# A change to a kernel

A Trainium2 kernel in raw Bass. Each change is traced through the code before it is run; then its result is given, and at the end why.

## The inputs

From the reference program:

~~~python
D_MODEL = 1024
BATCH = 1
SEQ = 256
DEPTH = 2
N_MIXERS = 3
BLOCK = 128
RMS_EPS = 1e-6
SWA_HEADS = 16
SWA_KV_HEADS = 2
SWA_HEAD_DIM = 64
SWA_WINDOW = 128
REL_BUCKETS = 32
REL_MAX_DIST = 128
SB_HEADS = 16
SB_HEAD_DIM = 64
MLA_HEADS = 16
MLA_NOPE_DIM = 64
MLA_ROPE_DIM = 32
MLA_V_DIM = 64
MLA_Q_RANK = 384
MLA_KV_RANK = 256
ROPE_THETA = 10000.0
FFN_DIM = 2816
N_EXPERTS = 8
TOP_K = 2
EXPERT_DIM = 3584
kernel_name = 'hybrid_swa_stickbreak_mla_moe_trunk'
_drawn_inputs = setup_inputs
def setup_inputs(seed: int = 0) -> dict:
    key = jax.random.key(seed)
    ks = jax.random.split(key, 24)
    f32 = jnp.float32
    nA, nB, nC = _n_layers_of(0), _n_layers_of(1), _n_layers_of(2)
    n_dense, n_moe = len(range(0, DEPTH, 2)), len(range(1, DEPTH, 2))
    def w(k, shape, fan_in):
        return jax.random.normal(k, shape, f32) * (fan_in ** -0.5)
    def gain(k, shape):
        return 1.0 + 0.02 * jax.random.normal(k, shape, f32)
    qkv_a = (SWA_HEADS + 2 * SWA_KV_HEADS) * SWA_HEAD_DIM
    mla_down = MLA_Q_RANK + MLA_KV_RANK + MLA_ROPE_DIM
    return {
        'x': jax.random.normal(ks[0], (BATCH, SEQ, D_MODEL), f32),
        'rel_bias': 0.5 * jax.random.normal(ks[1], (REL_BUCKETS, SWA_HEADS), f32),
        'attn_norm': gain(ks[2], (DEPTH, D_MODEL)),
        'ffn_norm': gain(ks[3], (DEPTH, D_MODEL)),
        'final_norm': gain(ks[4], (D_MODEL,)),
        'swa_w_qkv': w(ks[5], (nA, D_MODEL, qkv_a), D_MODEL),
        'swa_b_qkv': 0.02 * jax.random.normal(ks[6], (nA, qkv_a), f32),
        'swa_sinks': 0.5 * jax.random.normal(ks[7], (nA, SWA_HEADS), f32),
        'swa_w_o': w(ks[8], (nA, SWA_HEADS * SWA_HEAD_DIM, D_MODEL), SWA_HEADS * SWA_HEAD_DIM),
        'sb_w_qkv': w(ks[9], (nB, D_MODEL, 3 * SB_HEADS * SB_HEAD_DIM), D_MODEL),
        'sb_w_o': w(ks[10], (nB, SB_HEADS * SB_HEAD_DIM, D_MODEL), SB_HEADS * SB_HEAD_DIM),
        'mla_w_down': w(ks[11], (nC, D_MODEL, mla_down), D_MODEL),
        'mla_q_norm': gain(ks[12], (nC, MLA_Q_RANK)),
        'mla_w_uq': w(ks[13], (nC, MLA_Q_RANK, MLA_HEADS * (MLA_NOPE_DIM + MLA_ROPE_DIM)), MLA_Q_RANK),
        'mla_kv_norm': gain(ks[14], (nC, MLA_KV_RANK)),
        'mla_w_ukv': w(ks[15], (nC, MLA_KV_RANK, MLA_HEADS * (MLA_NOPE_DIM + MLA_V_DIM)), MLA_KV_RANK),
        'mla_w_o': w(ks[16], (nC, MLA_HEADS * MLA_V_DIM, D_MODEL), MLA_HEADS * MLA_V_DIM),
        'ffn_w_gate': w(ks[17], (n_dense, D_MODEL, FFN_DIM), D_MODEL),
        'ffn_w_up': w(ks[18], (n_dense, D_MODEL, FFN_DIM), D_MODEL),
        'ffn_w_down': w(ks[19], (n_dense, FFN_DIM, D_MODEL), FFN_DIM),
        'moe_router': w(ks[20], (n_moe, D_MODEL, N_EXPERTS), D_MODEL),
        'moe_w_gate': w(ks[21], (n_moe, N_EXPERTS, D_MODEL, EXPERT_DIM), D_MODEL),
        'moe_w_up': w(ks[22], (n_moe, N_EXPERTS, D_MODEL, EXPERT_DIM), D_MODEL),
        'moe_w_down': w(ks[23], (n_moe, N_EXPERTS, EXPERT_DIM, D_MODEL), EXPERT_DIM),
    }
def setup_inputs(seed=0):
    import zlib
    import numpy as np
    out = dict(_drawn_inputs(seed))
    spreads = {}
    factors = {'final_norm': 2.872, 'swa_sinks': 5.349}
    for name, (base, spread) in spreads.items():
        noise = np.random.default_rng([zlib.crc32(name.encode()), seed]).standard_normal(out[name].shape)
        drawn = base * np.exp(spread * noise) if base else spread * noise
        out[name] = __import__('jax').numpy.asarray(drawn.astype(out[name].dtype))
    for name, factor in factors.items():
        out[name] = (out[name] * factor).astype(out[name].dtype)
    return out
~~~

## The kernel

This version passes the check below. Parts that the changes do not touch are left out, as marked.

~~~python
from contextlib import ExitStack
import numpy as np
import concourse.bass as bass
from concourse import mybir
F32 = mybir.dt.float32
F32R = mybir.dt.float32r
I32 = mybir.dt.int32
U32 = mybir.dt.uint32
ALU = mybir.AluOpType
ACT = mybir.ActivationFunctionType
AX = mybir.AxisListType
P = 128
SEQ, D = 256, 1024
TB = SEQ // P
DT = D // P
HALF = 512
DH = D // HALF
# ... lines 18 to 21 left out
GROUP = 4
# ... lines 23 to 25 left out
E, EDIM = 8, 3584
BT = HALF // P
QUAD = 32
GROUPS = P // QUAD
CHUNKS = 3
CAP = CHUNKS * QUAD
SPAN = EDIM // GROUPS
# ... lines 33 to 35 left out
SPAN_TILES = SPAN // P
OUT = D // GROUPS
SLOTS = 8
SLOT = EDIM
LOADS = 2 * DT + 2 * GROUPS
LANDED = (16, 32, 48)
LIGHT = (1, 7)
LIGHT_CHUNKS = 2
LIGHT_CAP = LIGHT_CHUNKS * QUAD
HEAVY_BEFORE = E - len(LIGHT)
RANKS = [LIGHT.index(n) + HEAVY_BEFORE if n in LIGHT else n - sum(m < n for m in LIGHT) for n in range(E)]
PASSES = 1 + -(-(SEQ - LIGHT_CAP) // LIGHT_CAP)
assert LIGHT[-1] == E - 1
def chunks(i):
    return CHUNKS if isinstance(i, int) and i % E not in LIGHT else LIGHT_CHUNKS
def ahead_of(i, heavy, light):
    if isinstance(i, int):
        return sum(light if e in LIGHT else heavy for e in range(i))
# ... lines 54 to 61 stand in the diff
SOFT_TOP = 30.0
LATE = 3
NORMS = [("attn_norm", 0), ("ffn_norm", 0), ("attn_norm", 1), ("ffn_norm", 1), ("final_norm", None)]
NORM_ORDER = [(tb, dh) for dh in range(DH) for tb in range(TB)]
HALF_T = DT // 2
# ... lines 67 to 114 left out
C_IDENT, C_TRI, C_BEFORE, C_FLIP, C_IOTA = 0, P, 2 * P, 3 * P, 4 * P
C_DESC = C_IOTA + SEQ
C_TOKEN = C_DESC + E
C_SLOT = C_TOKEN + 3 * TB
# ... lines 119 to 132 left out
    for tb in range(TB):
# ... lines 134 to 155 left out
        self.at, self.fills, self.frees, self.next = {}, [0] * 8, [0] * 8, 0
    def use(self, key, bank=None, counted=True):
        if bank is None:
            bank = self.next
            self.next = (bank + 1) % 8
        self.at[key] = (bank, self.fills[bank], self.frees[bank])
        self.fills[bank] += 1
        self.frees[bank] += counted
LAST = H // GROUP - 1
def plan():
# ... lines 166 to 182 left out
        for t, bank in enumerate(banks):
# ... lines 184 to 194 left out
    for tb, bank in enumerate((4, 5)):
        u.use(("wo0", 0, tb), bank)
    u.use(("oT0", 1), 6)
    for tb, bank in enumerate((2, 7)):
# ... lines 199 to 204 left out
        for j, bank in enumerate(banks):
# ... lines 206 to 217 left out
    for tb in range(TB):
# ... lines 219 to 223 left out
    for j, bank in ((2, 6), (3, 2)):
# ... lines 225 to 234 left out
        for tb in range(TB):
# ... lines 236 to 239 left out
        for tb in range(TB):
            u.use(("wo1", dh, tb), (4, 5, 0, 1)[2 * dh + tb])
    transposed("xT", (2, 3, 6, 7))
    u.use("quad logits", 4)
    u.use("logits", 5)
    u.use("places", 0)
    u.use(("first gather", 0), 1)
    u.use(("first gather", 1), 5)
    u.use("first slots", 7)
    fills, frees = list(u.fills), list(u.frees)
    for kind in ("g", "u"):
        for b in range(2 * CHUNKS):
# ... lines 252 to 257 stand in the diff
    frees = [b - a for a, b in zip(frees, u.frees)]
    return u.at, fills, frees
USES, FILLS, FREES = plan()
SKIPPED = [(kind, b) for kind in ("g", "u") for b in range(2 * LIGHT_CHUNKS, 2 * CHUNKS)] + [("y", 1)]
# ... lines 262 to 268 stand in the diff
    def __init__(self, engine, sem):
        self.engine, self.sem, self.n, self.i, self.each = engine, sem, 0, None, 0
    def mark(self, instruction):
        instruction.then_inc(self.sem, 1)
# ... lines 273 to 275 left out
    def loop(self, i, first, each):
        self.i, self.each = i, each
        self.n -= first * each
# ... lines 279 to 283 left out
def build(nc, a):
    ctx = ExitStack()
    with ctx:
        def sb(name, shape, dt=F32):
            return ctx.enter_context(nc.sbuf_tensor(name, shape, dt))
        def sem(name):
            return ctx.enter_context(nc.semaphore(name))
# ... lines 291 to 332 left out
        item_expert = sb("item_expert", [P, E], I32)
        pcol = sb("pcol", [P, TB, 1])
        top = sb("top", [P, TB, E])
        top_at = sb("top_at", [P, TB, E], U32)
        token = sb("token", [P, TB, 3])
        next_slots = sb("next_slots", [P, 3])
# ... lines 339 to 346 stand in the diff
        split_size = 2 * SPLIT * unit_size
        input_size = 2 * DT * SEQ
        with nc.sbuf_tensor("split_area", [P, split_size + input_size + 6 * HALF], F32R) as split_area:
            pass
# ... lines 351 to 367 left out
        before = consts[:, C_BEFORE:C_BEFORE + P]
        flip = consts[:, C_FLIP:C_FLIP + P]
        iota = consts[:, C_IOTA:C_IOTA + SEQ]
# ... lines 371 to 414 left out
        act_up = work[:, 0:CHUNKS * SPAN].rearrange("p (c f) -> p c f", c=CHUNKS)
        w0 = CHUNKS * SPAN
        place = work[:, w0:w0 + TB * CAP].rearrange("p (t s) -> p t s", t=TB)
        w0 += TB * CAP
        x_gained = [work[:, w0 + n * HALF:w0 + (n + 1) * HALF] for n in range(TB)]
        w0 = (SLOTS // 2) * SLOT
        gathered = late_area[:, w0:w0 + DT * CAP].rearrange("p (t s) -> p t s", t=DT)
        w0 = split_size + input_size
        hidden_turned = late_area[:, w0:w0 + CHUNKS * SPAN].rearrange("p (c f) -> p c f", c=CHUNKS)
        y_sb = qT[:, 0:CHUNKS, 0:OUT]
        h_rows = kv_area[:, 0:CHUNKS * OUT].rearrange("p (c n) -> p c n", c=CHUNKS)
        quad_logits = kv_area[:, D:D + SEQ]
        place_back = kv_area[:, D:D + CHUNKS * SEQ].rearrange("p (c s) -> p c s", c=CHUNKS)
        slot_rows = consts[:, C_SLOT:C_SLOT + CHUNKS]
        minus_slot_rows = consts[:, C_SLOT + CHUNKS:C_SLOT + 2 * CHUNKS]
# ... lines 430 to 440 stand in the diff
        hidden_ready = sem("hidden_ready")
        next_rows_ready = sem("next_rows_ready")
        gathered_ready = sem("gathered_ready")
        x_added = sem("x_added")
        place_back_ready = sem("place_back_ready")
# ... lines 446 to 452 left out
        psum_full = [sem(f"psum_full{n}") for n in range(8)]
        psum_free = [sem(f"psum_free{n}") for n in range(8)]
# ... lines 455 to 501 left out
        items_ready = sem("items_ready")
        order_ready = sem("order_ready")
        place_ready = sem("place_ready")
# ... lines 505 to 514 stand in the diff
        stored = sem("stored")
# ... lines 516 to 522 stand in the diff
        def filled(ins, key):
# ... lines 524 to 539 stand in the diff
                full(eng, key)
            else:
                eng.wait_ge(units_used, COUNTED[n])
        def load_used(eng, m, i):
            if m in LOAD_ENDS:
                full(eng, load_end(m, i), i)
            else:
                eng.wait_ge(loads_used, i * LOAD_COUNTED[-1] + LOAD_COUNTED[m])
# ... lines 548 to 558 left out
        def make_high_halves(act, n):
            r, c = n % RAW, narrow.get(n, HALF)
            act.wait_ge(raw_full[r], 16)
            for part, signal in ((0, half_high), (1, high_done)):
                tiles = slice(part * HALF_T // 2, (part + 1) * HALF_T // 2)
                nc.scalar.copy(high[n % SPLIT][:, tiles, 0:c], raw[r][:, tiles, 0:c]).then_inc(signal, 1)
        def make_low_halves(dve, n, halves):
            r, c = n % RAW, narrow.get(n, HALF)
            for part, made, signal in ((0, half_high, half_low), (1, high_done, low_done)):
                dve.wait_ge(made, halves if part == 0 else n + 1)
                tiles = slice(part * HALF_T // 2, (part + 1) * HALF_T // 2)
# ... lines 570 to 605 left out
        def _(sp):
            for tb in range(TB):
                sp.dma_start(x[:, tb, :], a["x"][0, tb * P:(tb + 1) * P, :]).then_inc(x_loaded[tb], 16)
            def load(n, dst, src):
                if n >= RAW:
                    sp.wait_ge(low_done, n - RAW + 1)
                sp.dma_start(dst, src).then_inc(raw_full[n % RAW], 16)
            def row_half(n, w, k, c0, c1):
                r0 = k * HALF_T * P
# ... lines 615 to 624 left out
            def quarters(n, w, c0):
                for k in range(2):
                    for dh in range(DH):
                        m, r0, lo = n + DH * k + dh, k * HALF_T * P, c0 + dh * HALF
                        load(m, raw[m % RAW][:, :, :],
                             w[r0:r0 + HALF_T * P, lo:lo + HALF].rearrange("(t p) n -> p t n", p=P))
            def rows(n, w, r0, r1):
# ... lines 632 to 637 left out
            sp.dma_start(consts[:, P:C_COLS], a["consts"][:, P:C_COLS]).then_inc(consts_loaded, 16)
            deep_half(AT["q0"] + 2, w, HALF)
            sp.wait_ge(rows_stored, 16)
            sp.dma_start(hankel,
                         bass.AP(bias_dram, 1, [[1, P], [2 * WINDOW, H], [1, WINDOW]])).then_inc(hankel_loaded, 16)
# ... lines 643 to 655 left out
            def slot_clear(m):
                if m < SLOTS // 2:
                    last = -(-(m + 1) * SLOT // unit_size)
                    sp.wait_ge(low_done, N_MOE - RAW + last)
                else:
                    full(sp, ("wo1", 0 if m == SLOTS // 2 else DH - 1, TB - 1))
            def expert_loads(e, i):
                for m in range(LOADS):
                    if m >= SLOTS:
                        load_used(sp, m - SLOTS, 0 if i is None else i)
                    elif i is None:
                        slot_clear(m)
                    else:
                        load_used(sp, m - SLOTS + LOADS, i - 1)
                    slot, arrived = slots[m % SLOTS], load_full[m % SLOTS]
                    if m < 2 * DT:
                        kind, t = ("gate", "up")[m // DT], m % DT
                        src = a["moe_w_" + kind][0][bass.ds(e, 1), t * P:(t + 1) * P, :].rearrange("o d f -> (o d) f")
                        sp.dma_start(slot, src).then_inc(arrived, 16)
                        continue
                    w = a["moe_w_down"][0][bass.ds(e, 1), :, :].rearrange("o (p r) d -> (o p) (r d)", p=P)
                    c0 = (m - 2 * DT) * SLOT
                    sp.dma_start(slot, w[:, c0:c0 + SLOT]).then_inc(arrived, 16)
            def expert_of(n):
                return sp.value_load(item_expert[0:1, n], min_val=0, max_val=E - 1)
            expert_loads(0, None)
            sp.wait_ge(order_ready, 1)
            for n in range(1, E):
                expert_loads(expert_of(slice(n, n + 1)), n)
            sp.wait_ge(items_ready, 1)
            items = sp.value_load(n_items[0:1, 0:1], min_val=E, max_val=PASSES * E)
            with sp.If(items > E):
# ... lines 688 to 696 stand in the diff
                        sp.wait_ge(half_scaled, 1)
                    else:
                        sp.wait_ge(h_ready, TB * GROUPS * (len(NORMS) - 1 - LATE) + DH * tb + dh + 1)
                    cols = slice(dh * HALF, (dh + 1) * HALF)
                    sp.dma_start(a["out"][0, tb * P:(tb + 1) * P, cols], h[:, tb, cols]).then_inc(stored, 16)
            sp.wait_ge(stored, 16 * TB * DH)
        @block.gpsimd
        def _(pool):
# ... lines 705 to 707 left out
            nc.gpsimd.affine_select(out=ident, in_=ones[:, :], compare_op=ALU.is_equal, fill=0.0, base=0, pattern=[[-1, P]],
                                    channel_multiplier=1).then_inc(ident_set, 1)
            nc.gpsimd.memset(minus_ones, -1.0).then_inc(ones_set, 1)
            taken(pool, "bias rows")
# ... lines 712 to 727 left out
            taken(pool, "columns")
# ... lines 729 to 733 left out
            nc.gpsimd.tensor_tensor(router[:, :, 0:E], router[:, :, 0:E],
                                    gains[3].unsqueeze(2).to_broadcast([P, DT, E]), ALU.mult).then_inc(router_ready, 1)
            for n in range(FT):
                pool.wait_ge(fail_ready, n + 1)
                if n >= 2:
                    for half in range(2):
                        full(pool, ("z", n - 2, half))
                nc.gpsimd.tensor_copy(fail_high[n % 2], soft[n % 2]).then_inc(fail_high_ready, 1)
# ... lines 742 to 749 stand in the diff
                for c in range(CHUNKS):
# ... lines 751 to 774 stand in the diff
            def load_gain(k):
                name, layer = NORMS[k]
                row = a[name].rearrange("(o d) -> o d", o=1) if layer is None else a[name][layer:layer + 1]
                if k > LATE:
                    act.wait_ge(h_ready, TB * GROUPS * (k - LATE))
# ... lines 780 to 784 left out
            def added(name):
                return lambda tb, dh: taken(act, (name, dh, tb))
# ... lines 787 to 809 left out
            def late_norm(k, name, unit, next_table, between=None):
                added = lambda tb, dh: taken(act, (name, dh, tb))
# ... lines 812 to 978 left out
            def routed_part(j):
                b = full(act, ("xT", j))
                freed(nc.scalar.copy(routed[:, 2 * j:2 * j + 2, :].rearrange("p t s -> p (t s)"), b), ("xT", j))
# ... lines 982 to 985 left out
            nc.scalar.activation(picks[:, 5, :], picks[:, 4, :], ACT.Exp).then_inc(gap_exp, 1)
            nc.scalar.preload_act_table(ACT.Silu)
            def item(i):
# ... lines 989 to 995 stand in the diff
                    p = full(act, ("y", 1), i)
                    freed(nc.scalar.copy(y_sb[:, 2, :], p[:, 0:OUT]), ("y", 1))
            b = full(act, ("first gather", 0))
            freed(nc.scalar.copy(gathered[:, 0:4, :], b[:, 0:4 * CAP].rearrange("p (t s) -> p t s", t=4)), ("first gather", 0))
            for n in range(E - 1):
                item(n)
            act.wait_ge(items_ready, 1)
            items = act.value_load(n_items[0:1, 0:1], min_val=E, max_val=PASSES * E)
            with act.Fori(E - 1, items) as i:
                item(i)
# ... lines 1006 to 1016 left out
        def _(dve):
# ... lines 1018 to 1024 left out
            def add_to_x(key, tb, dh, i=None, scale=None):
                b = full(dve, key, i)
                part = x[:, tb, dh * HALF:(dh + 1) * HALF]
                if scale is None:
                    ins = V.tensor_tensor(part, part, b, ALU.add)
                else:
                    ins = V.scalar_tensor_tensor(part, b, scale, part, ALU.mult, ALU.add)
                freed(ins, key)
# ... lines 1033 to 1036 left out
            def norm(k, name=None, unit=None):
# ... lines 1038 to 1047 left out
                def scaled(tb, quarters=range(GROUPS)):
                    for q in quarters:
                        rows, gain = [v.rearrange("p (t q f) -> p q t f", q=GROUPS, f=QUAD)[:, q, :, :]
                                      for v in (x[:, tb, :], gain_row[:, :])]
                        V.scalar_tensor_tensor(h[:, tb, q * OUT:(q + 1) * OUT].rearrange("p (t f) -> p t f", f=QUAD), rows,
                                               rstd[:, k, tb:tb + 1], gain, ALU.mult, ALU.mult).then_inc(h_ready, 1)
# ... lines 1054 to 1077 left out
            def input_part_low(name, j):
                inputs[0] += 1
                dve.wait_ge(input_high_ready, inputs[0])
                part = slice(2 * j, 2 * j + 2)
# ... lines 1082 to 1092 left out
            def row_scales(k, unit=None):
# ... lines 1094 to 1100 left out
                V.tensor_tensor(diagonal, ident.unsqueeze(1).to_broadcast([P, TB, P]),
                                rstd[:, k, :].unsqueeze(2).to_broadcast([P, TB, P]), ALU.mult).then_inc(diagonal_ready, 1)
# ... lines 1103 to 1153 left out
            V.tensor_scalar(minus_sinks[:, :].rearrange("p (g f j) -> p g f j", g=H // GROUP, f=2),
                            sinks[:, :].rearrange("p (g j f) -> p g f j", g=H // GROUP, f=2),
                            -1.0, None, ALU.mult).then_inc(minus_sinks_ready, 1)
            spread_scales(0)
            b = full(dve, "columns")
            V.tensor_scalar(first_biases[:, :], b[:, 0:2], SCALE, None, ALU.mult).then_inc(first_biases_ready, 1)
# ... lines 1160 to 1170 left out
            def biased(g):
# ... lines 1172 to 1174 left out
                for kind, c0, c1 in (("s1", 0, 2 * P), ("s0", 2 * P, 3 * P)):
                    for half in range(2):
                        first = GROUP * g + half
# ... lines 1178 to 1205 left out
            V.tensor_tensor(qT[:, 0:2, :], b.rearrange("p (t s) -> p t s", t=2), by_token(spread),
                            ALU.mult).then_inc(first_queries_ready, 1)
# ... lines 1208 to 1248 left out
            for kind, b in block_order(FFN_BLOCKS):
                if whole_depth(("ffn", kind, b)):
                    for c in range(2):
                        cols = slice(c * HALF, (c + 1) * HALF)
                        n = AT[("ffn", kind, b)] + c
                        if kind == "gate":
                            halves_added(("fg", b, c), n, f_gate[:, cols])
                            gate = f_gate[:, cols].rearrange("p (t s) -> p t s", t=2)
                            V.tensor_tensor(gate, gate, by_token(spread), ALU.mult).then_inc(gate_scaled, 1)
                        else:
# ... lines 1259 to 1262 left out
                            V.tensor_tensor(f_prod[:, cols], f_silu[:, cols], f_up[:, cols], ALU.mult).then_inc(prod_ready, 1)
# ... lines 1264 to 1285 left out
                elif kind == "down" and b < FFN_BLOCKS - 2:
                    ffn_low(b + 1)
                    if b == 1:
                        V.tensor_scalar(mask_scale[:, :], ident, -MASKED, None, ALU.mult).then_inc(masks_ready, 1)
# ... lines 1290 to 1293 left out
            for j in range(FT // 2):
                if j >= 2:
                    sums = head_sums[j % 2]
                    halves_added(("q1", j), AT["q1"] + j, sums)
                    V.scalar_tensor_tensor(qT[:, 2 * j:2 * j + 2, :], sums.rearrange("p (t s) -> p t s", t=2), SCALE,
                                           by_token(spread), ALU.mult, ALU.mult).then_inc(heads_ready, 1)
# ... lines 1300 to 1306 left out
            def keys_scaled(j):
                V.tensor_tensor(kT[:, 2 * j:2 * j + 2, :], head_sums[j % 2].rearrange("p (t s) -> p t s", t=2),
                                by_token(spread), ALU.mult).then_inc(heads_ready, 1)
# ... lines 1310 to 1360 left out
            def link(ins):
                steps.mark(ins)
                steps.settle()
# ... lines 1364 to 1377 left out
            taken(dve, "logits")
            for tb in range(TB):
                ins = V.max(top[:, tb, :], logits[:, tb, :])
            link(ins)
            for tb in range(TB):
                ins = V.max_index(top_at[:, tb, :], top[:, tb, :], logits[:, tb, :])
            link(ins)
            link(V.tensor_copy(R[2], top_at[:, :, :]))
            V.tensor_tensor(K[4], top[:, :, 1], top[:, :, 0], ALU.subtract).then_inc(gap_ready, 1)
            expert = iota[:, 0:E].unsqueeze(1).to_broadcast([P, TB, E])
            for n, chosen in ((0, R[1]), (1, R[4])):
                ins = V.tensor_tensor(chosen, expert, R[2][:, :, n:n + 1].to_broadcast([P, TB, E]), ALU.is_equal)
            link(ins)
# ... lines 1391 to 1393 left out
            link(V.scalar_tensor_tensor(first_posm, b[:, 0:TB * E].rearrange("p (t e) -> p t e", t=TB), 1.0, R[6],
                                        ALU.add, ALU.mult))
            for tb in range(TB):
                ins = V.tensor_scalar(place[:, tb, :], iota[:, 1:CAP + 1], first_posm[:, tb, 0:1], None, ALU.is_equal)
            ins.then_inc(place_ready, 1)
            last_scaled[2]()
            def at_pass(n):
                return slice(n % E, n % E + 1) if isinstance(n, int) else bass.ds(n & (E - 1), 1)
            def choose(e):
                steps.mark(V.tensor_copy(pcol[:, :, :], posm[:, :, e]))
                steps.settle()
                for tb in range(TB):
                    ins = V.tensor_scalar(place[:, tb, :], iota[:, 1:CAP + 1], pcol[:, tb, :], None, ALU.is_equal)
# ... lines 1407 to 1411 left out
            def slots_spread():
                steps.settle()
                for j in range(GROUPS):
# ... lines 1415 to 1430 stand in the diff
                choose_weights(at_pass(i + 1))
                p = full(dve, "next", i)
                freed(V.tensor_copy(next_slots[0:CAP, :], p[0:CAP, 0:3]), "next")
                taken(dve, "next", i)
                slots_spread()
                for c in range(CHUNKS):
                    V.scalar_tensor_tensor(next_row[c][:, :], next_sum[:, c, 0:1], float(GROUPS), quarter[:, c:c + 1],
                                           ALU.mult, ALU.add).then_inc(next_rows_ready, 1)
                for b in range(2 * chunks(i)):
                    p = full(dve, ("u", b), i)
                    taken(dve, ("g", b), i)
                    weight = slot_sum[:, b // 2, 1:2]
                    hidden_part = by_rows_of_down(swiglu_part(b))
                    freed(V.scalar_tensor_tensor(hidden_part, from_bank(p), weight, hidden_part, ALU.mult, ALU.mult), ("u", b))
                    taken(dve, ("u", b), i)
                    V.transpose(hidden_turned[:, b // 2, b % 2 * PART:(b % 2 + 1) * PART],
                                swiglu_part(b)).then_inc(hidden_ready, 1)
                dve.wait_ge(rows_gathered, i * (16 * CHUNKS) + 16 * CHUNKS)
# ... lines 1449 to 1461 stand in the diff
                V.tensor_tensor(part, part, bank[:, first:first + 2, 0:OUT], ALU.add).then_inc(x_added, 1)
            def items_ordered():
                link(V.scalar_tensor_tensor(order_key[:, :], by_expert[:, 2 * TB, :], float(E), tie, ALU.mult, ALU.subtract))
                link(V.tensor_tensor(item_at[:, :, :], order_key[:, :].unsqueeze(1).to_broadcast([P, E, E]),
                                     order_key[:, :].unsqueeze(2).to_broadcast([P, E, E]), ALU.is_gt))
                link(V.tensor_reduce(order_rank[:, :], item_at[:, :, :], axis=AX.X, op=ALU.add))
                link(V.tensor_tensor(item_at[:, :, :], order_rank[:, :].unsqueeze(1).to_broadcast([P, E, E]),
                                     rank_row.unsqueeze(2).to_broadcast([P, E, E]), ALU.is_equal))
                rows = [P, 2 * TB + 2, E, E]
                link(V.tensor_tensor(item_parts[:, :, :, :], by_expert[:, :, :].unsqueeze(2).to_broadcast(rows),
                                     item_at[:, :, :].unsqueeze(1).to_broadcast(rows), ALU.mult))
                link(V.tensor_reduce(by_item[:, :, :], item_parts[:, :, :, :], axis=AX.X, op=ALU.add))
                V.tensor_copy(item_expert[:, :], item_experts).then_inc(order_ready, 1)
                link(V.tensor_tensor(order_key[:, :], item_counts, cap_row, ALU.subtract))
                link(V.tensor_reduce(crowd[:, 0:1], order_key[:, :], axis=AX.X, op=ALU.max))
                for n in range(1, PASSES):
                    V.tensor_scalar(crowd[:, n:n + 1], crowd[:, 0:1], float((n - 1) * LIGHT_CAP), float(E), ALU.is_gt, ALU.mult)
                link(V.memset(crowd[:, PASSES:PASSES + 1], float(E)))
                link(V.tensor_reduce(crowd[:, PASSES + 1:PASSES + 2], crowd[:, 1:PASSES + 1], axis=AX.X, op=ALU.add))
                V.tensor_copy(n_items[:, :], crowd[:, PASSES + 1:PASSES + 2]).then_inc(items_ready, 1)
            V.tensor_copy(by_expert[:, 2 * TB + 1, :], iota[:, 0:E])
            freed(V.tensor_copy(by_expert[:, 2 * TB, :], b[:, TB * E:(TB + 1) * E]), "places")
            taken(dve, "places")
            dve.wait_ge(gap_exp, 1)
            link(V.tensor_scalar(K[6], K[5], 1.0, None, ALU.add))
            link(V.reciprocal(K[7], K[6]))
            link(V.tensor_tensor(K[8], K[5], K[7], ALU.mult))
            link(V.tensor_tensor(R[7], R[1], wide(K[7]), ALU.mult))
            link(V.tensor_tensor(R[8], R[4], wide(K[8]), ALU.mult))
            link(V.tensor_tensor(first_comb, R[7], R[8], ALU.add))
            weights_of(first_comb[:, :, 0:1])
            b = full(dve, ("first gather", 1))
            freed(V.tensor_copy(gathered[:, 4:8, :], b[:, 0:4 * CAP].rearrange("p (t s) -> p t s", t=4)), ("first gather", 1))
            b = full(dve, "first slots")
            freed(V.tensor_copy(next_slots[0:CAP, :], b[0:CAP, 0:3]), "first slots")
            taken(dve, "first slots")
            slots_spread()
# ... lines 1499 to 1505 stand in the diff
                steps.loop(i, E - 1, 7)
# ... lines 1507 to 1513 stand in the diff
                V.tensor_tensor(total_sq[:, tb:tb + 1], sumsq[:, tb, 0:1], sumsq[:, tb, 1:2],
                                ALU.add).then_inc(total_sq_ready, 1)
            def root_inverse(tb):
                dve.wait_ge(root_ready, TB * k + tb + 1)
                V.reciprocal(rstd[:, k, tb:tb + 1], root[:, tb:tb + 1]).then_inc(rstd_ready, 1)
            def half_scaled_here(tb, dh):
                cols = slice(dh * HALF, (dh + 1) * HALF)
                V.scalar_tensor_tensor(h[:, tb, cols], x[:, tb, cols], rstd[:, k, tb:tb + 1], gain_row[:, cols],
                                       ALU.mult, ALU.mult).then_inc(h_ready, 1)
# ... lines 1523 to 1536 left out
            V.tensor_tensor(x_gained[1], x[:, 1, HALF:D], gain_row[:, HALF:D], ALU.mult).then_inc(half_gained, 1)
# ... lines 1538 to 1541 left out
        def _(pe):
            def mm(out, lhsT, rhs, start, stop, **kw):
                return nc.tensor.matmul(out, lhsT, rhs, start=start, stop=stop, **kw)
# ... lines 1545 to 1594 left out
            def tokens(tb):
                return slice(tb * P, (tb + 1) * P)
# ... lines 1597 to 1689 left out
            def keys_and_values_flipped():
# ... lines 1691 to 1693 left out
                for tb in range(TB):
                    ins = mm(b[:, tb * P:(tb + 1) * P], kv_rows[:, tb, 0:KV * HD], flip, tb == 0, tb == TB - 1,
                             skip_group_check=True)
# ... lines 1697 to 1796 left out
            def ffn_down(b):
                n0 = AT[("ffn", "down", b)]
                pe.wait_ge(f_low_ready, b + 1)
                for k in range(end(("ffn", "down", b)) - n0 + 1):
# ... lines 1801 to 1806 left out
                    for tb, s, dh in steps:
                        key = ("fy", dh, tb)
                        first = b == 0 and k == 0 and s == 0
# ... lines 1810 to 1834 left out
            def sb_scores(n):
# ... lines 1836 to 1844 left out
                for half in range(2):
                    diagonal = z[half].rearrange("p (k s) -> p k s", k=TB)[:, :, 0:P]
                    ins = mm(diagonal, mask_scale[:, :], mask_tri[:, :].unsqueeze(1).to_broadcast([P, TB, P]), False, False,
                             skip_group_check=True)
# ... lines 1849 to 1865 left out
            def sb_sums(n):
                pe.wait_ge(fail_high_ready, n + 1)
                pe.wait_ge(fail_low_ready, n + 1)
                for half in range(2):
                    b = bank[:, USES[("z", n, half)][0], :]
                    parts = (fail_high[n % 2][:, half, :], fail_low[n % 2][:, half, :])
# ... lines 1872 to 1933 left out
            for t in range(DT):
# ... lines 1935 to 1937 left out
                ins = mm(b[j * QUAD:(j + 1) * QUAD, 0:SEQ], router[:, t, :], routed[:, t, :], t < 4, t >= 4,
                         skip_group_check=True)
# ... lines 1940 to 1942 left out
            for tb in range(TB):
                ins = mm(b[:, tb * E:(tb + 1) * E], quad_logits[:, tokens(tb)], fold, tb == 0, tb == TB - 1,
                         skip_group_check=True)
# ... lines 1946 to 1953 left out
            def quad(j):
                return slice(j * QUAD, (j + 1) * QUAD)
            def first_gather():
                outs = [begin(pe, ("first gather", part)) for part in range(2)]
                for tb in range(TB):
                    pe.wait_ge(h_ready, GROUPS * (tb + 1))
                    for part in range(2):
                        for n in range(HALF_T):
                            for q in range(GROUPS):
                                c0 = q * OUT + (part * HALF_T + n) * QUAD
                                ins = mm(outs[part][quad(q), n * CAP:(n + 1) * CAP], h[:, tb, c0:c0 + QUAD], place[:, tb, :],
                                         tb == 0 and n == 0, tb == TB - 1, skip_group_check=True)
                        if tb == TB - 1:
                            filled(ins, ("first gather", part))
            def slot_sums(key, i=None):
                b = begin(pe, key, i)
                for tb in range(TB):
                    for c in range(CHUNKS):
                        ins = mm(b[quad(c), 0:3], place[:, tb, quad(c)], token[:, tb, :], tb == 0, tb == TB - 1,
                                 skip_group_check=True)
                filled(ins, key)
# ... lines 1975 to 1980 left out
            def gate_or_up(kind, m0, i):
                def part(b, t, w):
                    key = (kind, b)
                    out = begin(pe, key, i) if t == 0 else bank[:, USES[key][0], :]
                    w = w.rearrange("p (j f r) -> p j f r", j=GROUPS, f=QUAD)
                    for j in range(GROUPS):
                        ins = mm(out[quad(j), 0:PART].rearrange("p (f r) -> p f r", f=QUAD), gathered[:, t, quad(b // 2)],
                                 w[:, j, :, b % 2 * TURNS:(b % 2 + 1) * TURNS], t == 0, t == DT - 1,
                                 skip_group_check=True)
                    if t == DT - 1:
                        filled(ins, key)
                    return ins
                joint, parts = DT if kind == "g" else DT - 2, 2 * chunks(i)
                for t in range(joint):
                    w = load(m0 + t, i)
                    for b in range(parts):
                        ins = part(b, t, w)
                    load_done(ins, m0 + t)
                last = [(t, load(m0 + t, i)) for t in range(joint, DT)]
                for b in range(parts):
                    for t, w in last:
# ... lines 2002 to 2008 stand in the diff
                    order = [(s, c) for s in range(SPAN_TILES) for c in range(chunks(i))]
                    if j == GROUPS - 1:
                        order.sort(key=lambda sc: (min(sc[0], SPAN_TILES // 2 + 1), sc[1] * (sc[0] > SPAN_TILES // 2)))
                    for s, c in order:
                        if s == SPAN_TILES // 2 and w[1] is None:
                            w[1] = load(m + 1, i)
                        n = j * SPAN_TILES + s
                        if n % (BLOCKS // 2) == 0:
                            pe.wait_ge(hidden_ready, ahead_of(i, 2 * CHUNKS, 2 * LIGHT_CHUNKS) + (2 * c + n // (BLOCKS // 2) + 1))
                        first, final = (j, s) == (0, 0), (j, s) == (GROUPS - 1, SPAN_TILES - 1)
                        key = ("y", c // 2)
                        out = begin(pe, key, i) if first and c != 1 else bank[:, USES[key][0], :]
                        cols = slice(c % 2 * OUT, (c % 2 + 1) * OUT)
                        for q in range(GROUPS):
                            part, c0 = divmod(s * D + q * OUT, SLOT)
                            ins = mm(out[quad(q), cols], hidden_turned[:, c, n * QUAD:(n + 1) * QUAD], w[part][:, c0:c0 + OUT],
                                     first and c != 1, final, skip_group_check=True)
                        if final and c > 0:
                            filled(ins, key)
# ... lines 2028 to 2033 stand in the diff
                else:
                    pe.wait_ge(gathered_ready, i * CHUNKS)
                gate_or_up("g", 0, i)
                pe.wait_ge(place_ready, i + 2)
# ... lines 2038 to 2048 stand in the diff
                    for c in range(LIGHT_CHUNKS):
                        for q in range(GROUPS):
                            ins = mm(bank[:, tb * GROUPS + q, 0:OUT], place_back[quad(q), c, tokens(tb)],
                                     y_sb[quad(q), c, :], c == 0, c == LIGHT_CHUNKS - 1, skip_group_check=True)
                    ins.then_inc(scattered, 1)
            keep_clock(("first gather", 1), 1)
# ... lines 2055 to 2057 left out
            slot_sums("first slots")
            for n in range(E - 1):
                item(n, n == 0)
            pe.wait_ge(items_ready, 1)
            items = pe.value_load(n_items[0:1, 0:1], min_val=E, max_val=PASSES * E)
            with pe.Fori(E - 1, items) as i:
                item(i)
            last_scattered(items - 1)
# ... lines 2066 to 2068 left out
def kernel(**inputs):
# ... lines 2070 to 2075 left out
    a = {name: nc.dram_tensor(f"in_{name}", v.shape, F32, kind="ExternalInput").ap() for name, v in arrays.items()}
    a["out"] = nc.dram_tensor("result", (1, SEQ, D), F32, kind="ExternalOutput").ap()
    build(nc, a)
    result = run_bass_kernel_spmd(nc, [{f"in_{name}": v for name, v in arrays.items()}], core_ids=[0])
    return result.results[0]["result"]
~~~

## The check

Each version is built for the chip and then run in the instruction-level simulator with its race detector on. The run must end, and the outputs must be finite and agree with the reference within bounds. A version can fail by a data race, a semaphore race, a deadlock, NaN or inf, wrong values, a read of memory that it has not written, or a refusal by the build. The simulator fills memory that was never written with NaN and refuses most reads of bytes that still belong to an earlier tile.

## Change 1, to the kernel above

~~~diff
--- before.py
+++ after.py
@@ -54,8 +54,6 @@
     return i * light + HEAVY_BEFORE * (heavy - light)
 QKV_TILES = (H + 2 * KV) * HD // P
 OTHERS = QKV_TILES + 2 * DT
-SUMS = 16 * CHUNKS
-SUM_STARTS = 16 * (TB + 1)
 EPS = 1e-6
 SCALE = HD ** -0.5
 MASKED = -1e30
@@ -252,6 +250,8 @@
             u.use((kind, b), b)
         if kind == "g":
             u.use("next", 7)
+    for q in range(GROUPS):
+        u.use(("back", q), q)
     for n in range(2):
         u.use(("y", n), 6 + n)
     fills = [b - a for a, b in zip(fills, u.fills)]
@@ -262,7 +262,9 @@
 SKIPS = [sum(USES[key][0] == b for key in SKIPPED) for b in range(8)]
 LIGHT_FILLS = [n - less for n, less in zip(FILLS, SKIPS)]
 LIGHT_FREES = [n - less for n, less in zip(FREES, SKIPS)]
-IN_LOOP = {"g", "u", "y", "next"}
+def none_back(b, i):
+    return int(b < GROUPS and not (isinstance(i, int) and i == 0))
+IN_LOOP = {"g", "u", "y", "next", "back"}
 def looped(key):
     return (key if isinstance(key, str) else key[0]) in IN_LOOP
 class Steps:
@@ -339,8 +341,6 @@
         next_sum = sb("next_sum", [P, CHUNKS, 3])
         slot_sum = sb("slot_sum", [P, CHUNKS, 3])
         quarter = sb("quarter", [P, CHUNKS])
-        slot_spare = sb("slot_spare", [P, CHUNKS])
-        slot_row = [sb(f"slot_row{c}", [P, 1], I32) for c in range(CHUNKS)]
         slot_token = sb("slot_token", [P, CHUNKS])
         next_row = [sb(f"next_row{c}", [P, 1], I32) for c in range(CHUNKS)]
         n_items = sb("n_items", [P, 1], I32)
@@ -430,11 +430,8 @@
         bank = ctx.enter_context(nc.psum_tensor("bank", [P, 8, HALF], F32))
         bias_dram = nc.dram_tensor("bias_dram", [H, 2 * WINDOW], F32)
         h_dram = nc.dram_tensor("h_dram", [SEQ * GROUPS, OUT], F32)
-        sum_dram = nc.dram_tensor("sum_dram", [(SEQ + CAP) * GROUPS, OUT], F32)
         def whole_rows(dram, r0, r1):
             return dram[r0 * GROUPS:r1 * GROUPS, :].rearrange("(r q) n -> r (q n)", q=GROUPS)
-        def sum_rows(r0, r1):
-            return whole_rows(sum_dram, r0, r1)
         load_full = [sem(f"load_full{n}") for n in range(SLOTS)]
         loads_used = sem("loads_used")
         scattered = sem("scattered")
@@ -505,10 +502,7 @@
         h_stored = sem("h_stored")
         weights_ready = sem("weights_ready")
         rows_gathered = sem("rows_gathered")
-        slots_ready = sem("slots_ready")
         pool_steps = sem("pool_steps")
-        summed = sem("summed")
-        x_back = sem("x_back")
         act_steps = sem("act_steps")
         dve_steps = sem("dve_steps")
         eps_set = sem("eps_set")
@@ -516,7 +510,7 @@
         def begin(pe, key, i=None):
             b, _, n = USES[key]
             if looped(key):
-                pe.wait_ge(psum_free[b], ahead_of(i, FREES[b], LIGHT_FREES[b]) + n)
+                pe.wait_ge(psum_free[b], ahead_of(i, FREES[b], LIGHT_FREES[b]) + (n - none_back(b, i)))
             elif n > 0:
                 pe.wait_ge(psum_free[b], n)
             return bank[:, b, :]
@@ -524,16 +518,13 @@
             ins.then_inc(psum_full[USES[key][0]], 1)
         def full(eng, key, i=None):
             b, n, _ = USES[key]
-            eng.wait_ge(psum_full[b], ahead_of(i, FILLS[b], LIGHT_FILLS[b]) + (n + 1) if looped(key) else n + 1)
+            eng.wait_ge(psum_full[b], ahead_of(i, FILLS[b], LIGHT_FILLS[b]) + (n + 1 - none_back(b, i)) if looped(key) else n + 1)
             return bank[:, b, :]
         def freed(ins, key):
             ins.then_inc(psum_free[USES[key][0]], 1)
         def taken(eng, key, i=None):
             b, _, n = USES[key]
-            eng.wait_ge(psum_free[b], ahead_of(i, FREES[b], LIGHT_FREES[b]) + (n + 1) if looped(key) else n + 1)
-        def results_copied(eng, i):
-            b, _, n = USES["next"]
-            eng.wait_ge(psum_free[b], ahead_of(i + 1, FREES[b], LIGHT_FREES[b]) + n)
+            eng.wait_ge(psum_free[b], ahead_of(i, FREES[b], LIGHT_FREES[b]) + (n + 1 - none_back(b, i)) if looped(key) else n + 1)
         def used(eng, n):
             key = ENDS[n]
             if key is not None:
@@ -688,9 +679,6 @@
                 with sp.Fori(E, items, E) as before_pass:
                     with sp.Fori(0, E) as n:
                         expert_loads(expert_of(bass.ds(n, 1)), before_pass + n)
-            sp.wait_ge(summed, (items - 1) * SUMS + SUM_STARTS)
-            for tb in range(TB):
-                sp.dma_start(x[:, tb, :], sum_rows(tb * P, (tb + 1) * P)).then_inc(x_back, 16)
             for tb in range(TB):
                 for dh in range(DH):
                     if (tb, dh) == (1, 1):
@@ -742,8 +730,6 @@
             for tb in range(TB):
                 pool.wait_ge(h_ready, (tb + 1) * GROUPS)
                 pool.dma_start(whole_rows(h_dram, tb * P, (tb + 1) * P), h[:, tb, :]).then_inc(h_stored, 16)
-                pool.dma_start(sum_rows(tb * P, (tb + 1) * P), x[:, tb, :]).then_inc(summed, 16)
-            pool.dma_start(sum_rows(SEQ, SEQ + CAP), x[0:CAP, 0, :]).then_inc(summed, 16)
             pool.wait_ge(h_stored, 16 * TB)
             def rows_for_next(i):
                 pool.wait_ge(next_rows_ready, i * CHUNKS + CHUNKS)
@@ -751,24 +737,11 @@
                     pool.sem_inc(pool_steps, 1)
                     pool.indirect_dma_start(out=h_rows[:, c, :], out_offset=None, in_=h_dram[:, :],
                                             in_offset=bass.IndirectOffsetOnAxis(next_row[c][:, 0:1], 0)).then_inc(rows_gathered, 16)
-            def results_added(i):
-                pool.wait_ge(slots_ready, i * CHUNKS + CHUNKS)
-                pool.wait_ge(summed, i * SUMS + SUM_STARTS)
-                taken(pool, ("y", 0), i)
-                results_copied(pool, i)
-                for c in range(CHUNKS):
-                    pool.sem_inc(pool_steps, 1)
-                    pool.indirect_dma_start(out=sum_dram[:, :],
-                                            out_offset=bass.IndirectOffsetOnAxis(slot_row[c][:, 0:1], 0),
-                                            in_=y_sb[:, c, :], in_offset=None, compute_op=ALU.add).then_inc(summed, 16)
             for n in range(E - 1):
                 rows_for_next(n)
-                if n < E - 2:
-                    results_added(n)
             pool.wait_ge(items_ready, 1)
             items = pool.value_load(n_items[0:1, 0:1], min_val=E, max_val=PASSES * E)
             with pool.Fori(E - 1, items) as i:
-                results_added(i - 1)
                 rows_for_next(i)
         @block.scalar
         def _(act):
@@ -989,7 +962,6 @@
                 for b in range(2 * chunks(i)):
                     p = full(act, ("g", b), i)
                     freed(nc.scalar.activation(by_rows_of_down(swiglu_part(b)), from_bank(p), ACT.Silu), ("g", b))
-                act.wait_ge(summed, i * SUMS + SUM_STARTS)
                 p = full(act, ("y", 0), i)
                 freed(nc.scalar.copy(y_sb[:, 0:2, :], p.rearrange("p (c n) -> p c n", c=2)), ("y", 0))
                 if chunks(i) == CHUNKS:
@@ -1415,16 +1387,23 @@
                     for c in range(CHUNKS):
                         ins = V.tensor_copy(next_sum[j * QUAD:(j + 1) * QUAD, c, :], next_slots[c * QUAD:(c + 1) * QUAD, :])
                 link(ins)
-            def item(i):
-                dve.wait_ge(summed, i * SUMS + SUM_STARTS)
+            def rows_placed(parts):
+                link(V.tensor_scalar(slot_token[:, :], slot_sum[:, :, 2], -float(SEQ), float(SEQ), ALU.mult, ALU.add))
+                link(V.tensor_tensor(slot_token[:, :], slot_token[:, :], slot_sum[:, :, 0], ALU.add))
+                for c in parts:
+                    ins = V.tensor_scalar(place_back[:, c, :], iota, slot_token[:, c:c + 1], None, ALU.is_equal)
+                ins.then_inc(place_back_ready, 1)
+            def results_added(i):
+                for q in range(GROUPS):
+                    p = full(dve, ("back", q), i).rearrange("p (t n) -> p t n", t=TB)
+                    part = x[:, :, q * OUT:(q + 1) * OUT]
+                    freed(V.tensor_tensor(part, part, p, ALU.add), ("back", q))
+            def item(i, first=False):
+                if not first:
+                    rows_placed(range(chunks(i - 1) if isinstance(i, int) else CHUNKS))
                 link(V.tensor_copy(slot_sum[:, :, :], next_sum[:, :, :]))
-                link(V.tensor_tensor(slot_spare[:, :], slot_sum[:, :, 2], minus_slot_rows, ALU.mult))
-                link(V.scalar_tensor_tensor(slot_spare[:, :], slot_sum[:, :, 0], float(GROUPS), slot_spare[:, :],
-                                            ALU.mult, ALU.add))
-                link(V.tensor_tensor(slot_spare[:, :], slot_spare[:, :], slot_rows, ALU.add))
-                for c in range(CHUNKS):
-                    rows = slot_spare if c < chunks(i) else slot_rows
-                    V.tensor_copy(slot_row[c][:, :], rows[:, c:c + 1]).then_inc(slots_ready, 1)
+                if chunks(i) < CHUNKS:
+                    link(V.memset(slot_sum[:, chunks(i):CHUNKS, 2:3], 0.0))
                 here = posm[:, :, at_pass(i)]
                 steps.mark(V.tensor_scalar(here, here, -float(chunks(i) * QUAD), None, ALU.add))
                 choose(at_pass(i + 1))
@@ -1449,13 +1428,8 @@
                 for c in range(CHUNKS):
                     V.transpose(gathered[:, :, c * QUAD:(c + 1) * QUAD],
                                 h_rows[:, c, :].rearrange("p (t f) -> p t f", t=DT)).then_inc(gathered_ready, 1)
-            def last_rows_added():
-                link(V.tensor_scalar(slot_token[:, :], slot_sum[:, :, 2], -float(SEQ), float(SEQ), ALU.mult, ALU.add))
-                link(V.tensor_tensor(slot_token[:, :], slot_token[:, :], slot_sum[:, :, 0], ALU.add))
-                for c in range(LIGHT_CHUNKS):
-                    ins = V.tensor_scalar(place_back[:, c, :], iota, slot_token[:, c:c + 1], None, ALU.is_equal)
-                ins.then_inc(place_back_ready, 1)
-                dve.wait_ge(x_back, 16 * TB)
+                if not first:
+                    results_added(i)
             def row_added(tb, dh):
                 first = tb * GROUPS + 2 * dh
                 part = x[:, tb, dh * HALF:(dh + 1) * HALF].rearrange("p (q n) -> p q n", q=2)
@@ -1499,7 +1473,7 @@
             link(V.tensor_tensor(quarter[:, :], slot_rows, minus_slot_rows, ALU.add))
             items_ordered()
             for n in range(E - 1):
-                item(n)
+                item(n, n == 0)
             dve.wait_ge(items_ready, 1)
             items = dve.value_load(n_items[0:1, 0:1], min_val=E, max_val=PASSES * E)
             with dve.Fori(E - 1, items) as i:
@@ -1507,7 +1481,7 @@
                 item(i)
                 steps.end()
             steps.after(items - 1)
-            last_rows_added()
+            rows_placed(range(LIGHT_CHUNKS))
             k = len(NORMS) - 1
             def sums_added(tb):
                 dve.wait_ge(sumsq_ready, len(NORM_ORDER) * k + DH * (tb + 1))
@@ -2002,7 +1976,21 @@
                         ins = part(b, t, w)
                         if b == parts - 1:
                             load_done(ins, m0 + t)
-            def expert_down(i):
+            def results_back(i):
+                pe.wait_ge(place_back_ready, i)
+                taken(pe, ("y", 0), i - 1)
+                if not isinstance(i, int) or chunks(i - 1) == CHUNKS:
+                    taken(pe, ("y", 1), i - 1 if isinstance(i, int) else E - 2)
+                parts = chunks(i - 1) if isinstance(i, int) else CHUNKS
+                outs = [begin(pe, ("back", q), i) for q in range(GROUPS)]
+                for tb in range(TB):
+                    for c in range(parts):
+                        for q in range(GROUPS):
+                            ins = mm(outs[q][:, tb * OUT:(tb + 1) * OUT], place_back[quad(q), c, tokens(tb)],
+                                     y_sb[quad(q), c, :], (tb, c) == (0, 0), c == parts - 1, skip_group_check=True)
+                            if (tb, c) == (TB - 1, parts - 1):
+                                filled(ins, ("back", q))
+            def expert_down(i, begun):
                 for j in range(GROUPS):
                     m = 2 * DT + 2 * j
                     w = [load(m, i), None]
@@ -2028,6 +2016,8 @@
                         if s == SPAN_TILES // 2 and c == chunks(i) - 1:
                             load_done(ins, m)
                     load_done(ins, m + 1)
+                    if j == 1 and begun:
+                        results_back(i)
             def item(i, first=False):
                 if first:
                     taken(pe, ("first gather", 0))
@@ -2038,11 +2028,13 @@
                 pe.wait_ge(weights_ready, i + 2)
                 slot_sums("next", i)
                 gate_or_up("u", DT, i)
-                expert_down(i)
+                expert_down(i, not first)
             def last_scattered(i):
-                pe.wait_ge(place_back_ready, 1)
+                pe.wait_ge(place_back_ready, i + 1)
                 for b in range(2 * CHUNKS):
                     taken(pe, ("u", b), i if b < 2 * LIGHT_CHUNKS else E - 2)
+                for q in range(GROUPS):
+                    taken(pe, ("back", q), i)
                 taken(pe, ("y", 0), i)
                 taken(pe, "next", i)
                 for tb in range(TB):
~~~

### Trace

1. The diff, hunk by hunk.
 - `SUMS`, `SUM_STARTS` are removed.
 - `plan` gains `("back", q)` on banks 0..3, after u and before y.
 - `none_back` and "back" in `IN_LOOP`.
 - `slot_spare`, `slot_row`, `sum_dram`, `sum_rows` and the semaphores `slots_ready`, `summed`, `x_back` go.
 - `begin`, `full`, `taken` subtract `none_back`; `results_copied` goes.
 - SP loses the reload of x. Pool loses the x stores and the accumulating scatters.
 - ACT loses its `summed` wait before writing `y_sb`.
 - DVE gains `rows_placed`, `results_added` and a memset of `slot_sum[..., 2:3]`; item 0 is `first`.
 - PE gains `results_back` after j == 1 of `expert_down`. `last_scattered` waits `place_back_ready` at i + 1 and takes the back banks.

2. Are the PSUM counts right? Per planned item, banks 0..3 have g, u, back = 3 fills and 3 frees; banks 4, 5 have 2; bank 6 has 1; bank 7 has next and y1 = 2. Item 0 never runs back. Let n be the pre-loop count of bank 0.
 - Item 0: g begins at n, u at n+1, with no subtraction. The true total afterwards is n+2.
 - Item 1: g begins at 3+n-1 = n+2, u at n+3, back at n+4; its free is n+5.
 - Item 2: g begins at 6+n-1 = n+5.
 - Register item 7: g at 21+n-1 = n+20, and the true total is 2+6*3 = 20.
 `SKIPPED` names nothing on banks 0..3, so light and heavy both count 3 there. `int(b < GROUPS and not (...))` keeps banks 4..7 unshifted. The counts agree.

3. Does a register i-1 break `ahead_of`? The form is `i * light + HEAVY_BEFORE * (heavy - light)`. At register 6 it gives 6 heavies, while items 0..5 hold 5 heavies and one light. `results_back(7)` calls `taken(pe, ("y", 0), i - 1)`. Bank 6 has heavy = light = 1, so the value is 6 either way. For y1 on bank 7, where they differ, the code uses the integer `E - 2`. SP's register calls start at item 8, so their i-1 is at least 7. No wrong value arises.

4. Steps on DVE: `steps.loop(i, E - 1, 7)` is unchanged. The old loop body marked: slot_sum copy, three slot_spare links, `here`, choose, spread = 7. The new body marks two links in `rows_placed`, the copy, the memset (register i has 2 chunks), `here`, choose, spread = 7. The constant holds.

5. `place_back` writes against reads. `rows_placed` in item i writes it and increments `place_back_ready` once, beginning at item 1, so after item i's it reads i. PE waits `place_back_ready, i`. Could DVE overwrite it in item i+1 while PE still reads? DVE ends item i with `full(dve, ("back", q), i)` for all four q, each filled by that bank's last matmul, (tb, c) = (1, parts-1). So every read of `place_back` is finished. After the loop a final increment makes the count items, and PE waits (items-1)+1 = items.

6. `y_sb`. ACT writes it in item i after `full(act, ("y", 0), i)`. PE fills y at j == 3, after `results_back(i)` at j == 1. The Trainium skill's TensorE page states that matmuls start and complete in program order, so y(i) full implies that item i-1's results have been read. This replaces the removed ACT wait. The read side is `taken ("y", 0), i-1`, plus y1 when item i-1 is heavy. At i=2 the previous item 1 is light: parts = 2 and only y0 is needed. At register 7 parts = 3 and y1 of item 6 is awaited.

7. Register i=8 reads `y_sb[:, 2, :]`, left from item 6. Is it added again? Item 7 ran `V.memset(slot_sum[:, chunks(i):CHUNKS, 2:3], 0.0)`, so `slot_token` for chunk 2 is 256 + token sum, at least 256. `iota` has SEQ columns, 0..255, so place_back is all zero there. The stale data is finite, since item 6 is heavy and copied it, so the product is 0 and not NaN. The memset touches column 2 only; the weights come from column 1. At register 7, slot_sum still holds item 6's flags and chunk 2 is placed properly. Item 6 as an integer skips the memset.

8. slot_sum order: `rows_placed` reads it with settled links before the copy from `next_sum` overwrites it. `next_sum` is rewritten only later, in `slots_spread`. Item 0 has no previous results and skips this. The loaded values therefore belong to item i-1, matching `y_sb`.

9. The matmuls. lhsT is `place_back[quad(q), c, tokens(tb)]`, 32x128; rhs is `y_sb[quad(q), c, :]`, 32x256; out is 128 partitions by 256 columns of bank q. Different row tiles of one tiling mode into one bank and quadrant, with nothing ordering them, would collide, but each q has its own bank. Start is set at (0,0) only: it clears the whole 2 KiB bank over all four quadrants, so tb=1, c=0 finds clear bits and overwrites. Its later chunks add. The open y accumulations are in banks 6 and 7 and are not cleared. Before them, `begin` waits for the DVE free of u(q). These operand forms equal those of `last_scattered`.

10. `results_added`: bank q viewed [P, 2, 256], x part [P, 2, 256], one PSUM input, fp32. Column order q*OUT matches `row_added`'s quarters. Across two items the same x bytes are read after write on DVE; links stand between (item i+1's `rows_placed` settles), and after the loop `rows_placed(range(LIGHT_CHUNKS))` settles before `row_added`, which also follows PE's scattering. Each settle waits on an instruction later in the same queue, and the VectorE queue is strict FIFO, so the x writes precede it. Final-norm readers of x follow `x_added`.

11. Could the waits cycle? DVE item i produces hidden_ready, then the gathered transposes, then waits for back. PE reaches back after needing hidden_ready, `place_back_ready` (start of DVE item i), y(i-1) from ACT and u frees, all earlier. PE's g(i+1) on banks 0..3 waits for `results_added(i)`, whose last condition is PE's back(i), already issued. ACT's item i needs only g and y fills. No cycle.

12. Removed waits elsewhere. Pool's `rows_for_next(i)` still waits next_rows_ready, and DVE still waits rows_gathered before it rewrites `next_row`. DVE's next increment follows its transposes out of `h_rows`. h's final overwrite follows rows_gathered, hence h_stored. SP's output DMAs wait `h_ready` or `half_scaled`. x no longer has DMA readers during the items.

13. `place_back` is now live from item 1, at kv_area columns 1024..1791; `h_rows` is 0..767 and disjoint. `quad_logits` overlaps, but PE consumed it before the logits, upstream of every item. Whether another omitted alias lives in those columns is not visible.

14. `last_scattered(items-1)`: banks 0..3 through back i, 4 and 5 through u at item 6, bank 6 through y0, bank 7 through next(i), which follows y1 of item 6. All eight are free before it writes.

15. Weighing: no fault was found. The riskiest access is PE's read of stale `y_sb` chunk 2 in loop items, closed by the flag memset and the `slot_token` offset of 256. Next is the count shift, closed by `none_back`. What remains is an unseen alias of kv_area. The forecast is a pass.

Verdict before the run: it passes the check (chance of passing: 88 in 100).

### Result

The version passed the check. It also gave the right result on a Trainium2 chip.

## Why change 1 passed

A near version failed with a data race:

~~~text
PsumBankConflict: PSUM bank conflict (core 0): Activation READ(bank) and the earlier DVE READ(bank) both use PSUM bank 0, partitions 0-31, and nothing orders them: the earlier instruction is DVE instruction #334 and engine Activation is only synchronized with DVE instructions through #332.
Prior Instruction I-2794 : DVE TensorCopy out=[dt.float32@route_set+176:[[192, 128], [1, 8]]] in=[dt.float32@bank_set+16:[[4096, 128], [1, 8]]]  update:S[psum_free0]++1
[cut]
~~~

From that version to this one (the hunks that bear on the fault; 3 others are left out):

~~~diff
--- before.py
+++ after.py
@@ -245,7 +245,4 @@
     u.use(("first gather", 1), 5)
     u.use("first slots", 7)
-    for q in range(GROUPS):
-        u.fills[q] -= 1
-        u.frees[q] -= 1
     fills, frees = list(u.fills), list(u.frees)
     for kind in ("g", "u"):
@@ -266,4 +263,6 @@
 LIGHT_FILLS = [n - less for n, less in zip(FILLS, SKIPS)]
 LIGHT_FREES = [n - less for n, less in zip(FREES, SKIPS)]
+def none_back(b, i):
+    return int(b < GROUPS and not (isinstance(i, int) and i == 0))
 IN_LOOP = {"g", "u", "y", "next", "back"}
 def looped(key):
@@ -512,5 +511,5 @@
             b, _, n = USES[key]
             if looped(key):
-                pe.wait_ge(psum_free[b], ahead_of(i, FREES[b], LIGHT_FREES[b]) + n)
+                pe.wait_ge(psum_free[b], ahead_of(i, FREES[b], LIGHT_FREES[b]) + (n - none_back(b, i)))
             elif n > 0:
                 pe.wait_ge(psum_free[b], n)
@@ -520,5 +519,5 @@
         def full(eng, key, i=None):
             b, n, _ = USES[key]
-            eng.wait_ge(psum_full[b], ahead_of(i, FILLS[b], LIGHT_FILLS[b]) + (n + 1) if looped(key) else n + 1)
+            eng.wait_ge(psum_full[b], ahead_of(i, FILLS[b], LIGHT_FILLS[b]) + (n + 1 - none_back(b, i)) if looped(key) else n + 1)
             return bank[:, b, :]
         def freed(ins, key):
@@ -526,5 +525,5 @@
         def taken(eng, key, i=None):
             b, _, n = USES[key]
-            eng.wait_ge(psum_free[b], ahead_of(i, FREES[b], LIGHT_FREES[b]) + (n + 1) if looped(key) else n + 1)
+            eng.wait_ge(psum_free[b], ahead_of(i, FREES[b], LIGHT_FREES[b]) + (n + 1 - none_back(b, i)) if looped(key) else n + 1)
         def used(eng, n):
             key = ENDS[n]
~~~

The printed code decides it: bank counters are absolute, so a shift for the absent item 0 `("back", q)` must start only at item 1. On banks 0 to 3 the plan has three uses per item, but item 0 makes two. With n earlier uses, its g begins at n; item 1's g must begin at 3+n-1 = n+2. On these banks `none_back` returns 0 for `i == 0` and 1 otherwise; on banks 4 to 7 it is always 0.

The near version lowered `u.fills[q]` and `u.frees[q]` by one before the loop uses were planned. Later items got the same numbers, but item 0 waited one short. `full(act, ("g", 0), 0)` then waited for n fills, already met by the fill of "places" on bank 0. Thus ACT could read while DVE still read "places". The message's DVE copy takes 8 columns at offset 16, which is `b[:, TB*E:(TB+1)*E]`, and raises `psum_free0`; the Activation read is likely item 0's g0. Two engines on one bank and quadrant are a collision by the Trainium skill's PSUM page, reads included.

The other new risk is the stale third chunk of `y_sb` from item 8 on. `V.memset(slot_sum[:, chunks(i):CHUNKS, 2:3], 0.0)` sends its tokens to 256 or above, outside `iota`'s 0..255.

The trace in hindsight. The forecast was right. Step 2 decided it: item 0 without subtraction, item 1's g at n+2, item 7's at n+20; all recount correctly. Step 7 closed the stale chunk, steps 5 and 6 the reuse of `place_back` and `y_sb`. Step 2 did not name what an early shift at item 0 would meet, the "places" read. Steps 4 and 10 rest partly on left-out lines of `Steps`, and step 13 left an unseen alias of `kv_area` open. The simulator pass found no fault from these in the tested build; the chip's right result shows one correct execution there. Whether passes beyond the first E items ran is not shown.

To carry over. When a use is added to a looped PSUM plan but skipped in the first item, compute the waits of that first item as well as the next: a global offset can be right for every later item and let the first be met by a fill from before the loop.
